# A change to a kernel

A Trainium2 kernel in raw Bass. Each change is traced through the code before it is run; then its result is given, and at the end why.

## The inputs

From the reference program:

~~~python
D_MODEL = 1024
BATCH = 1
SEQ = 512
DEPTH = 1
D_FF = 2816
A_WIDTH = 512
A_GROUPS = 8
A_GROUP_DIM = A_WIDTH // A_GROUPS
CHUNK = 128
B_HEADS = 8
B_QK_DIM = 64
B_V_DIM = 2 * B_QK_DIM
B_WIDTH = B_HEADS * B_V_DIM
ROPE_THETA = 500000.0
ROT_DIM = B_QK_DIM // 4
Q_BLOCK = 128
NORM_EPS = 1e-6
LN_EPS = 1e-5
COL_SIZES = (D_MODEL, D_MODEL, 2 * A_WIDTH,
             B_HEADS * 2 * B_QK_DIM, B_HEADS * 2 * B_QK_DIM, B_WIDTH)
IN_COLS = sum(COL_SIZES)
COL_SPLITS = tuple(int(c) for c in np.cumsum(COL_SIZES)[:-1])
_first_inputs = first_inputs
_narrow_inputs = first_inputs
D_SSM = 512
SSM_GROUP = 16
N_SSM_GROUPS = D_SSM // SSM_GROUP
SSM_STATE = 64
D_ATTN = D_MODEL - D_SSM
HEAD_DIM = 64
N_Q_HEADS = D_ATTN // HEAD_DIM
N_KV_HEADS = 2
Q_PER_KV = N_Q_HEADS // N_KV_HEADS
KV_DIM = N_KV_HEADS * HEAD_DIM
D_IN = D_SSM + D_ATTN + 2 * KV_DIM
WINDOW = 128
BLOCK = 128
N_BUCKETS = 32
MAX_DISTANCE = 128
CONV_WIDTH = 3
N_MOD = 6
EPS = 1e-6
NEG_INF = -1e30
def setup_inputs(seed=0):
    out = dict(first_inputs(seed))
    for name, value in second_inputs(seed + 1).items():
        if name != "x":
            out[name + "_2"] = value
    return out
def setup_inputs(seed=0):
    import zlib
    import numpy as np
    out = dict(_drawn_inputs(seed))
    spreads = {}
    factors = {'a_ln_gain': 4.415,
     'a_ln_bias': 4.485,
     'b_lambda_q1': 53.12,
     'norm1_w_2': 4.799,
     'lam_re_2': 64.0,
     'lam_im_2': 38.496,
     'log_dt_2': 45.56,
     'ssm_b_re_2': 48.976,
     'ssm_b_im_2': 52.64,
     'ssm_c_re_2': 53.52,
     'ssm_c_im_2': 51.296,
     'b_glu_2': 8.0,
     'q_norm_w_2': 8.0,
     'k_norm_w_2': 8.0,
     'sinks_2': 189.535,
     'out_norm_ssm_2': 6.604,
     'out_norm_attn_2': 6.439,
     'norm2_w_2': 4.353,
     'conv_b_2': 8.0}
    for name, (base, spread) in spreads.items():
        noise = np.random.default_rng([zlib.crc32(name.encode()), seed]).standard_normal(out[name].shape)
        drawn = base * np.exp(spread * noise) if base else spread * noise
        out[name] = jnp.asarray(drawn.astype(out[name].dtype))
    for name, factor in factors.items():
        out[name] = (out[name] * factor).astype(out[name].dtype)
    return out
~~~

## The kernel

This version passes the check below. Parts that the changes do not touch are left out, as marked.

~~~python
import math
from contextlib import ExitStack
import numpy as np
import concourse.bass as bass
from concourse import mybir
F32 = mybir.dt.float32
F32R = mybir.dt.float32r
I32 = mybir.dt.int32
ALU = mybir.AluOpType
ACT = mybir.ActivationFunctionType
AX = mybir.AxisListType
P = 128
T = 512
TB = T // P
# ... lines 15 to 17 left out
KF = FF // P
A_W = 512
A_G = 8
HEADS = 8
# ... lines 22 to 74 left out
ROW_COUNTS = tuple(max(a + n for t, a, n in ROWS.values() if t == tile) for tile in range(3))
class Steps:
    def __init__(self, engine, semaphore):
        self.engine, self.semaphore, self.n = engine, semaphore, 0
# ... lines 79 to 82 left out
def build(nc, inp, rel_onehot, out, last="ffn3"):
# ... lines 84 to 89 left out
    with ExitStack() as ctx:
# ... lines 91 to 93 left out
        def S(name):
            if name not in sems:
                sems[name] = ctx.enter_context(nc.semaphore(name))
            return sems[name]
        B = [ctx.enter_context(nc.psum_tensor(f"bank{i}", [P, T], F32)) for i in range(8)]
# ... lines 99 to 102 left out
        tmp = sb("tmp", [P, 6, T])
        rstd = sb("rstd", [P, T])
        ident = sb("ident", [P, P])
# ... lines 106 to 109 left out
        stat = sb("stat", [P, 96])
# ... lines 111 to 136 left out
        h_hi, h_lo, o_tok, yb_hi, yb_lo, rot, sc_a, sc_v, sc_p = overlay(
            2 * KD,
            (0, "h_hi", [P, KD, T], F32R), (KD, "h_lo", [P, KD, T], F32R),
            (0, "o_tok", [P, TB, D], F32), (0, "yb_hi", [P, KD, T], F32R), (KD, "yb_lo", [P, KD, T], F32R),
# ... lines 141 to 153 left out
        vg, u_g, ya_hi, ya_lo, qT, kT, vtok, ga, gb, aT, m_hi, m_lo, ln_g, ln_b, wsT, ws_in, bs, qk_raw0, qk_raw1 = overlay(
# ... lines 155 to 157 left out
            (12, "qT", [P, HEADS, T], F32), (20, "kT", [P, HEADS, T], F32), (28, "vtok", [P, TB, D], F32),
            (36, "ga", [P, KD, T], F32),
            (0, "gb", [P, KD, T], F32), (8, "aT", [P, 2, T], F32),
# ... lines 161 to 166 left out
        (u2, q2T, k2T, v2, bbT, cT, yat, b_in, bb, c_in, bd, bias, hank, k2_dup, q_sq, k_sq, pT, prob,
         z, z_hi, z_lo) = overlay(
# ... lines 169 to 173 left out
            (36, "bd", [P, NS, P], F32), (40, "bias", [P, NQ, 2 * P], F32), (28, "hank", [P, NQ, 2 * P], F32),
# ... lines 175 to 185 left out
        def sw_cols(first, u):
            return stat[:, first + 4 * (u % 2):first + 4 * (u % 2) + 4]
# ... lines 188 to 214 left out
        UNITS = [(h, i) for h in range(HEADS) for i in range(TB)]
# ... lines 216 to 296 left out
        def _(pool):
            done = Steps(pool, S("pool_done"))
            done(pool.memset(ones[:], 1.0))
            done(pool.memset(ident[:], 0.0))
            done(pool.memset(causal[:], 0.0))
            done(pool.affine_select(out=ident[:], in_=ident[:], compare_op=ALU.not_equal, fill=1.0, base=0,
# ... lines 303 to 347 left out
        def _(act):
            done = Steps(act, S("act_done"))
            def split(n, i=None):
# ... lines 351 to 360 left out
                act.copy(w_hi[i % 2][:], w_raw[i % 2][:]).then_inc(S("w_hi_done"), 1)
            def norm(name, tiles, ready, count, shift=None, hi=None, width=D):
# ... lines 363 to 370 left out
                act.activation(rstd[:], B[7][:], ACT.Sqrt, scale=1.0 / width, bias=eps_col).then_inc(S("norm_root"), 1)
                for k in range(count):
                    act.wait_ge(S("norm_h"), at + k + 1)
                    source = tmp[:, 2 + k % 4, :]
                    if shift is None:
                        act.copy(hi[:, k, :], source).then_inc(S("norm_hi"), 1)
                    else:
                        act.activation(hi[:, k, :], source, ACT.Identity, bias=shift(k)).then_inc(S("norm_hi"), 1)
            def rotations(st):
# ... lines 380 to 384 left out
                act.activation(rot_cs[:, 0, :], rot_abs[:], ACT.Sin, scale=-TWO_PI, bias=half_pi_col).then_inc(S("rot_made"), 1)
                act.wait_ge(S("rot_made"), st * 2 + 2)
                act.dma_start(rot_dram[:, bass.ds(st, 1)].rearrange("w s p t -> p (w s) t"), rot_cs[:]).then_inc(S("rot_stored"), 16)
            def swiglu(name):
                base = BASE[name]
                for start, stop, _, rots in PHASES[name]:
                    if not rots:
                        act.wait_ge(S("rot_stored"), 16 * (BESIDE_AT[name] + BESIDE_STEPS + 1))
                    with act.Fori(start, stop) as i:
# ... lines 394 to 401 left out
                        for t in range(2):
                            act.wait_ge(S("hid"), i * 2 + (HID[name] + t + 3))
                            act.copy(hid_hi[:, bass.ds(i * 2 + t, 1), :], tmp[:, 2 + t:3 + t, :]).then_inc(S("hid_hi"), 1)
# ... lines 405 to 446 left out
            for half in range(2):
                own = slice(64 * half, 64 * half + 64)
                act.activation(s5[own, 2, :], log_dt[own, half::2], ACT.Exp).then_inc(S("prep_a"), 1)
            act.wait_ge(S("prep_v"), 1)
            act.activation(small[:, 10:12], small[:, 8:10], ACT.Exp).then_inc(S("prep_a"), 1)
            act.wait_ge(S("prep_v"), 2)
            act.activation(s5[:, 3, :], s5[:, 15, :], ACT.Exp).then_inc(S("prep_a"), 1)
            act.wait_ge(S("prep_v"), 3)
            for angle, sine, cosine in ((s5[:, 4, :], s5[:, 6, :], s5[:, 7, :]), (ang[:, 0], sin_t[:], cos_t[:])):
                act.activation(sine, angle, ACT.Sin).then_inc(S("prep_a"), 1)
                done(act.activation(cosine, angle, ACT.Abs))
                act.activation(cosine, cosine, ACT.Sin, scale=-1.0, bias=half_pi_col).then_inc(S("prep_a"), 1)
# ... lines 459 to 461 left out
            if "mixer" in stages:
# ... lines 463 to 469 left out
                norm("nm", x, lambda eng, k: wait_x(eng, "ffn1", k), KD)
                def tokens(name, evacuate):
                    n = PART[name][0]
                    split(n + 2)
                    for b in range(TB):
                        if b == TB - 1:
                            split(n + 3)
                        act.wait_ge(S("pe_done"), used(n + 1, b + 1))
                        evacuate(b)
                def features(name, evacuate):
                    n, panels, _ = PART[name]
                    for i in range(panels):
                        for t in range(2):
                            if t == 1:
                                split(n + i + 2)
                            act.wait_ge(S("pe_done"), used(n + i, 2 * t + 2))
                            evacuate(2 * i + t)
                tokens("v_gm", lambda b: act.activation(vg[:, b, :], B[b][:], ACT.Gelu).then_inc(S("v_gm_out"), 1))
                features("u_gm", lambda t: act.activation(u_g[:, t, :], bank_of(t)[:], ACT.Gelu).then_inc(S("u_gm_out"), 1))
                act.wait_ge(S("ln_var"), 1)
                act.activation(stat[:, 40:44], stat[:, 36:40], ACT.Sqrt, bias=ln_eps_col).then_inc(S("ln_root"), 1)
                def turned(j):
                    dst = (qT, kT)[j // 2]
                    for f in range(4):
                        act.wait_ge(S("qk_t"), 4 * j + f + 1)
                        act.copy(dst[:, 4 * (j % 2) + f, :], B[4 + f % 2][:]).then_inc(S("qk_t_out"), 1)
                for j in range(4):
                    raw = qk_raw[j % 2]
                    if j >= 2:
                        act.wait_ge(S("qk_t"), 4 * (j - 1))
                    tokens(f"qk{j}", lambda b: act.copy(raw[:, b, :], B[b][:]).then_inc(S(f"qk{j}_out"), 1))
                    act.wait_ge(S(f"qk{j}_out"), TB)
                    if j:
                        act.wait_ge(S("qk_done"), j)
                    act.activation(tmp[:, 0:4, :], raw[:], ACT.Square).then_inc(S("qk_sq"), 1)
                    act.wait_ge(S("qk_ssq"), j + 1)
                    act.activation(stat[:, 0:32], stat[:, 0:32], ACT.Sqrt, scale=1.0 / QK, bias=eps_col).then_inc(S("qk_root"), 1)
                    if j == 1:
                        for f in range(2):
                            act.wait_ge(S("ws_t"), f + 1)
                            act.copy(wsT[:, 4 * f:4 * f + 4, :], B[6 + f][:].rearrange("p (g t) -> p g t", g=4)).then_inc(S("ws_t_out"), 1)
                        for f in range(4):
                            act.wait_ge(S("ya_h"), 2 * f + 2)
                            act.copy(ya_hi[:, f, :], tmp[:, 4 + f % 2, :]).then_inc(S("ya_hi_out"), 1)
                    if j:
                        turned(j - 1)
                for g in range(2):
                    if g == 0:
                        act.wait_ge(S("ya_h"), 8)
                    tokens(f"v{g}", lambda b: act.copy(vtok[:, b, g * T:(g + 1) * T], B[b][:]).then_inc(S(f"v{g}_out"), 1))
                    if g == 0:
                        turned(3)
                features("g_a", lambda t: act.activation(ga[:, t, :], bank_of(t)[:], ACT.Sigmoid).then_inc(S("g_a_out"), 1))
                for i in range(2):
                    split(PART["a_proj"][0] + i + 2)
                features("g_b", lambda t: act.activation(gb[:, t, :], bank_of(t)[:], ACT.Sigmoid).then_inc(S("g_b_out"), 1))
                def soft(u):
                    h, i = UNITS[u]
# ... lines 528 to 557 stand in the diff
                    act.wait_ge(S("yb_h"), h + 1)
                    act.copy(yb_hi[:, h, :], tmp[:, h % 4, :]).then_inc(S("yb_hi_out"), 1)
                def parts(name, evacuate=None):
                    n, panels, outs = PART[name]
                    for i in range(panels):
                        split(n + i + 2)
                        if evacuate:
                            for t in range(outs // panels):
                                evacuate(i * outs // panels + t)
                def m_hi_out(t):
                    act.wait_ge(S("m_h"), t + 1)
                    act.copy(m_hi[:, t, :], tmp[:, t % 4, :]).then_inc(S("m_hi_out"), 1)
                parts("b_proj", m_hi_out)
                parts("w_out")
            if "ffn2" in stages:
                norm("n2", x, lambda eng, k: wait_x(eng, "mixer", k), KD)
                swiglu("ffn2")
                down("ffn2")
            if "mix2" in stages:
                s5_b = [inp[f"ssm_b_{part}_2"].rearrange("o (s two) n h -> (two n) (o s) h", two=2) for part in ("re", "im")]
                wait_x(act, "ffn2", KD - 1)
                for i in range(2):
                    act.dma_start(b_in[:, i], s5_b[i]).then_inc(S("s5_landed"), 16)
                    c_v = inp[f"ssm_c_{('re', 'im')[i]}_2"].rearrange("o (c g) h n -> (g h) (o c) n", c=4)
                    for twice in range(2):
                        act.dma_start(c_in[:, i, :, twice, :], c_v).then_inc(S("s5_landed"), 16)
                act.wait_ge(S("band_stored"), 16)
                act.dma_start(hank[:], bass.AP(band_dram, 0, [[1, P], [BAND, NQ], [1, 2 * P]])).then_inc(S("hank_landed"), 16)
                act.wait_ge(S("mod_made"), 2)
                norm("p1", x, lambda eng, k: wait_x(eng, "ffn2", k), KD, shift=lambda k: mod[:, k:k + 1])
                n = PART["u2"][0]
                for i in range(2):
                    for t in range(2):
                        if t == 1:
                            split(n + i + 2)
                        act.wait_ge(S("pe_done"), used(n + i, 2 * t + 2))
                        act.copy(u2[:, 2 * i + t, :], bank_of(2 * i + t)[:]).then_inc(S("u2_out"), 1)
                for g in range(4):
                    act.wait_ge(S("bias_flipped"), g + 1)
                    act.copy(bias[:, 2 * g:2 * g + 2, :], B[4 + g][:].rearrange("p (h k) -> p h k", h=2)).then_inc(S("bias_out"), 1)
                for g in range(8):
                    act.wait_ge(S("bb_t"), g + 1)
                    act.copy(bbT[:, g // 4, 4 * (g % 4):4 * (g % 4) + 4, :],
                             B[4 + g % 2][:].rearrange("p (s c) -> p s c", s=4)).then_inc(S("bb_t_out"), 1)
                n = PART["q2"][0]
                split(n + 2)
                for b in range(TB):
                    if b == TB - 1:
                        split(n + 3)
                    act.wait_ge(S("pe_done"), used(n + 1, b + 1))
                    act.copy(q2_raw[:, b, :], B[b][:]).then_inc(S("q2_out"), 1)
                act.wait_ge(S("q2_out"), TB)
                act.activation(q_sq[:], q2_raw[:], ACT.Square).then_inc(S("qk2_sq"), 1)
                n = PART["kv2"][0]
                for b in range(TB):
                    act.wait_ge(S("pe_done"), used(n, b + 1))
                    act.copy(k2_raw[:, b, :], B[b][:, 0:NKV * QK]).then_inc(S("k2_out"), 1)
                    for twice in range(2):
                        act.copy(v2[:, b, :, twice, :], B[b][:, NKV * QK:2 * NKV * QK].rearrange("p (n d) -> p n d", n=NKV)).then_inc(S("v2_out"), 1)
# ... lines 617 to 620 left out
                act.activation(stat[:, 0:40], stat[:, 0:40], ACT.Sqrt, scale=1.0 / QK, bias=eps_col).then_inc(S("qk2_root"), 1)
                for f in range(6):
                    act.wait_ge(S("qk2_t"), f + 1)
                    dst = q2T[:, f, :] if f < 4 else k2T[:, f - 4, :]
                    act.copy(dst, B[4 + f % 2][:]).then_inc(S("qk2_t_out"), 1)
                def sw_exp(u):
# ... lines 627 to 629 left out
                    for h in range(4):
                        p = prob[:, u % 2, h, lo:]
                        act.activation(p, p, ACT.Exp, bias=sw_cols(48, u)[:, h:h + 1], accum_out=sw_cols(56, u)[:, h:h + 1]).then_inc(S("sw_exp"), 1)
                    act.activation(sw_cols(64, u), sw_cols(64, u), ACT.Exp).then_inc(S("sw_exp"), 1)
                def sw_turned(u):
                    if u >= 2:
                        act.wait_ge(S("sw_pv"), u - 1)
                    for i, kb in enumerate(SW_BLOCKS[u]):
                        act.wait_ge(S("sw_t"), SW_BEFORE[u] + i + 1)
                        act.copy(pT[:, u % 2, kb, :], B[5 + kb][:]).then_inc(S("sw_t_out"), 1)
                def sw_out(u):
# ... lines 641 to 643 left out
                    for half in range(2):
                        rows_of = slice(64 * half, 64 * half + 64)
                        act.copy(yat[rows_of, 2 * n:2 * n + 2, b * P:(b + 1) * P], o[rows_of, :, half, :]).then_inc(S("sw_out"), 1)
# ... lines 647 to 655 left out
                for t in range(4):
                    act.wait_ge(S("z_out"), t + 1)
                    act.copy(z_hi[:, t, :], z[:, t, :]).then_inc(S("z_hi_out"), 1)
                n = PART["glu"][0]
                split(n + 2)
                for t in range(4):
                    act.wait_ge(S("pe_done"), used(n, t + 1))
                    act.activation(tmp[:, 4 + t % 2, :] if t < 2 else tmp[:, t, :], bank_of(t)[:], ACT.Sigmoid, bias=col("b_glu_2", t)).then_inc(S("glu_gate"), 1)
# ... lines 664 to 667 left out
            if "ffn3" in stages:
                norm("p2", x, lambda eng, k: wait_x(eng, "mix2", k), KD, shift=lambda k: mod[:, 24 + k:25 + k])
                base = BASE["ffn3"]
                with act.Fori(0, GU_STEPS) as i:
                    for half in range(2):
                        split(i * 2 + (base + 2 + half), base + half)
                        for t in range(2):
                            act.wait_ge(S("pe_done"), i * 8 + (4 * base + 4 * half + 2 * t + 2))
                            act.wait_ge(S("hid"), i * 2 + (HID["ffn3"] + t + 1))
                            act.activation(tmp[:, 2 * half + t, :], B[2 * half + t][:], ACT.Identity,
                                           scale=col_at("conv_w_2:2", i * 2, KF * half + t),
                                           bias=col_at("conv_b_2", i * 2, KF * half + t)).then_inc(S("ffn3_own"), 1)
# ... lines 680 to 682 left out
                    for t in range(2):
                        act.wait_ge(S("hid"), i * 2 + (HID["ffn3"] + t + 3))
                        act.copy(hid_hi[:, bass.ds(i * 2 + t, 1), :], tmp[:, 4 + t:5 + t, :]).then_inc(S("hid_hi"), 1)
                down("ffn3")
            for b in range(TB):
                act.wait_ge(S("out_t"), 2 * b + 2)
                act.copy(x_in[:, b, T:D], B[4 + (2 * b + 1) % 4][:]).then_inc(S("out_turned1"), 1)
        @block.vector
        def _(dve):
# ... lines 692 to 700 left out
            def norm(name, tiles, count, gain, shift=None, hi=None, lo=None):
# ... lines 702 to 704 left out
                done(dve.reciprocal(rstd[:], rstd[:]))
# ... lines 706 to 813 left out
            for i in range(2):
                done(dve.tensor_tensor(lam_in[:, 2 * i, :], lam_in[:, 2 * i, :], lam_in[:, 2 * i + 1, :], ALU.mult))
                ins = dve.tensor_reduce(small[:, 8 + i:9 + i], lam_in[:, 2 * i, :], AX.X, ALU.add)
# ... lines 817 to 841 left out
            posf = stat[:, 0:TB]
# ... lines 843 to 858 left out
            done(dve.reciprocal(tv, tv))
# ... lines 860 to 869 left out
            if "mixer" in stages:
# ... lines 871 to 882 left out
                dve.tensor_copy(stat[:, 36:40], tmp[:, 5, 1:2 * TB:2]).then_inc(S("ln_var"), 1)
                part_splits("u_gm")
                dve.wait_ge(S("ln_root"), 1)
                done(dve.reciprocal(stat[:, 40:44], stat[:, 40:44]))
                dve.wait_ge(S("ln_landed"), 32)
                for b in range(TB):
                    done(dve.tensor_scalar(vg[:, b, :], vg[:, b, :], tmp[:, 5, 2 * b:2 * b + 1], stat[:, 40 + b:41 + b],
                                           ALU.subtract, ALU.mult))
                    done(dve.tensor_tensor(vg[:, b, :], vg[:, b, :], ln_g[:], ALU.mult))
                    dve.tensor_tensor(vg[:, b, :], vg[:, b, :], ln_b[:], ALU.add).then_inc(S("ln_out"), 1)
                def heads(j):
                    raw = qk_raw[j % 2][:].rearrange("p b (h d) -> p (b h) d", d=QK)
                    n = TB * HEADS
                    dve.wait_ge(S("qk_sq"), j + 1)
                    dve.tensor_reduce(stat[:, 0:n], tmp[:, 0:4, :].rearrange("p b (h d) -> p (b h) d", d=QK), AX.X, ALU.add).then_inc(S("qk_ssq"), 1)
                    dve.wait_ge(S("qk_root"), j + 1)
                    done(dve.reciprocal(stat[:, 0:n], stat[:, 0:n]))
                    done(dve.tensor_tensor(raw, raw, spread(stat[:, 0:n], [P, n, QK]), ALU.mult))
                    done(dve.tensor_tensor(raw, raw, gains[:, j // 2:j // 2 + 1, :].to_broadcast([P, n, QK]), ALU.mult))
                    raw4 = qk_raw[j % 2][:].rearrange("p b (h d) -> p b h d", d=QK)
                    r1, r2 = raw4[:, :, :, 0:ROT], raw4[:, :, :, ROT:2 * ROT]
                    shape = [P, TB, HEADS, ROT]
                    cos_b, sin_b = (a[:].unsqueeze(2).to_broadcast(shape) for a in (cos_t, sin_t))
                    t = [tmp[:, 0, 256 * (i % 2):256 * (i % 2) + 256] if i < 2 else tmp[:, 1, 256 * (i % 2):256 * (i % 2) + 256] for i in range(4)]
                    t = [a.rearrange("p (b h d) -> p b h d", b=TB, h=HEADS) for a in t]
                    dve.wait_ge(S("qk_ssq"), j + 1)
                    done(dve.tensor_tensor(t[0], r1, cos_b, ALU.mult))
                    done(dve.tensor_tensor(t[1], r2, sin_b, ALU.mult))
                    done(dve.tensor_tensor(t[2], r2, cos_b, ALU.mult))
                    done(dve.tensor_tensor(t[3], r1, sin_b, ALU.mult))
                    done(dve.tensor_tensor(r1, t[0], t[1], ALU.subtract))
                    dve.tensor_tensor(r2, t[2], t[3], ALU.add).then_inc(S("qk_done"), 1)
                def gmlp():
                    dve.wait_ge(S("bs_landed"), 32)
                    dve.wait_ge(S("u_gm_out"), 4)
                    for f in range(4):
                        y = tmp[:, 4 + f % 2, :]
                        dve.wait_ge(S("f_done"), f + 1)
                        dve.tensor_tensor(y.rearrange("p (c t) -> p c t", c=TB), B[6 + f % 2][:].rearrange("p (c t) -> p c t", c=TB),
                                          bs[:, f:f + 1, :].to_broadcast([P, TB, P]), ALU.add).then_inc(S("ya_h"), 1)
                        dve.wait_ge(S("ya_h"), 2 * f + 1)
                        dve.tensor_tensor(y, y, u_g[:, f, :], ALU.mult).then_inc(S("ya_h"), 1)
                        dve.wait_ge(S("ya_hi_out"), f + 1)
                        dve.tensor_tensor(ya_lo[:, f, :], y, ya_hi[:, f, :].bitcast(F32), ALU.subtract).then_inc(S("ya_split"), 1)
                for j in range(4):
                    part_splits(f"qk{j}")
                    heads(j)
                    if j == 1:
                        gmlp()
                part_splits("v0")
                part_splits("v1")
                part_splits("g_a")
                n = PART["a_proj"][0]
                for i in range(2):
                    for t in range(4):
                        dve.wait_ge(S("pe_done"), used(n + i, t + 1))
                        g = ga[:, 4 * i + t, :]
                        dve.wait_ge(S("g_a_out"), 4 * i + t + 1)
                        dve.tensor_tensor(g, g, bank_of(t)[:], ALU.mult).then_inc(S("a_proj_out"), 1)
                    split(n + i + 2)
# ... lines 943 to 959 stand in the diff
                    a = tmp[:, 4 + s, :keys]
                    dve.tensor_scalar(a, tmp[:, 2 * s, :keys], r[:, 0:1], None, ALU.mult).then_inc(S("at_a"), 1)
# ... lines 962 to 971 stand in the diff
                    o = o_tok[:, i, :].rearrange("p (h d) -> p h d", h=HEADS)
                    dve.tensor_tensor(o, o, spread(stat[:, 16 + i * HEADS:16 + (i + 1) * HEADS], [P, HEADS, P]), ALU.mult).then_inc(S("o_scaled"), 1)
                dve.wait_ge(S("yb_t"), HEADS)
                for h in range(HEADS + 1):
                    if h < HEADS:
                        if h >= 4:
                            dve.wait_ge(S("yb_split"), h - 3)
                        dve.tensor_scalar(tmp[:, h % 4, :], B[h][:], col("b_subln", 0), 1.0 - LAM_INIT, ALU.mult, ALU.mult).then_inc(S("yb_h"), 1)
                    if h:
                        dve.wait_ge(S("yb_hi_out"), h)
                        dve.tensor_tensor(yb_lo[:, h - 1, :], tmp[:, (h - 1) % 4, :], yb_hi[:, h - 1, :].bitcast(F32), ALU.subtract).then_inc(S("yb_split"), 1)
                n, panels, _ = PART["b_proj"]
                for i in range(panels):
                    for t in range(2 * i, 2 * i + 2):
                        y = tmp[:, t % 4, :]
                        dve.wait_ge(S("pe_done"), used(n + i, 2 * (t % 2) + 2))
                        if t >= 4:
                            dve.wait_ge(S("m_split"), t - 3)
                        dve.tensor_tensor(y, gb[:, t, :], bank_of(t)[:], ALU.mult).then_inc(S("b_proj_out"), 1)
                        dve.wait_ge(S("b_proj_out"), t + 1)
                        dve.tensor_tensor(y, y, ga[:, t, :], ALU.add).then_inc(S("m_h"), 1)
                    split(n + i + 2)
                    for t in range(2 * i, 2 * i + 2):
                        dve.wait_ge(S("m_hi_out"), t + 1)
                        dve.tensor_tensor(m_lo[:, t, :], tmp[:, t % 4, :], m_hi[:, t, :].bitcast(F32), ALU.subtract).then_inc(S("m_split"), 1)
                n, panels, _ = PART["w_out"]
                for i in range(panels):
                    for t in range(2 * i, 2 * i + 2):
                        dve.wait_ge(S("pe_done"), used(n + i, 2 * (t % 2) + 2))
                        dve.tensor_tensor(x[:, t, :], x[:, t, :], bank_of(t)[:], ALU.add).then_inc(S("mixer_x"), 1)
                    split(n + i + 2)
            if "ffn2" in stages:
                norm("n2", x, KD, lambda k: col("ffn2_norm", k))
                swiglu("ffn2")
                down("ffn2", lambda j, t: 0.5)
            if "mix2" in stages:
                dve.wait_ge(S("mod_made"), 2)
                for i, name in enumerate(("norm1_w_2", "norm2_w_2")):
                    at = 8 + 24 * i
                    done(dve.scalar_tensor_tensor(gain2[:, i, :], mod[:, at:at + 8], 1.0, cols(name), ALU.add, ALU.mult))
                norm("p1", x, KD, lambda k: gain2[:, 0, k:k + 1], lambda k: mod[:, k:k + 1])
                n, panels, _ = PART["u2"]
                for i in range(panels):
                    split(n + i + 2)
                dve.wait_ge(S("s5_landed"), 96)
                shape = [P, NS, SG]
                f_re_b, f_im_b = (s5[:, row, :].unsqueeze(2).to_broadcast(shape) for row in (11, 12))
                t = [tmp[:, 4, 256 * i:256 * i + 256].rearrange("p (s h) -> p s h", s=NS) for i in range(2)]
                for part, (first, second, op) in enumerate(((0, 1, ALU.subtract), (1, 0, ALU.add))):
                    done(dve.tensor_tensor(t[0], b_in[:, first], f_re_b, ALU.mult))
                    done(dve.tensor_tensor(t[1], b_in[:, second], f_im_b, ALU.mult))
                    done(dve.tensor_tensor(bb[:, part], t[0], t[1], op))
                for part in range(2):
                    if part:
                        dve.wait_ge(S("bb_t"), 4)
                    done(dve.memset(bd[:], 0.0))
                    for s4 in range(4):
# ... lines 1029 to 1045 left out
                dve.tensor_reduce(stat[:, 0:32], q_sq[:].rearrange("p b (h d) -> p (b h) d", d=QK), AX.X, ALU.add).then_inc(S("qk2_ssq"), 1)
                dve.wait_ge(S("qk2_sq"), 2)
                dve.tensor_reduce(stat[:, 32:40], k_sq[:].rearrange("p b (h d) -> p (b h) d", d=QK), AX.X, ALU.add).then_inc(S("qk2_ssq"), 1)
                split(PART["kv2"][0] + 2)
                dve.wait_ge(S("qk2_root"), 1)
                done(dve.reciprocal(stat[:, 0:40], stat[:, 0:40]))
                q_v = q2_raw[:].rearrange("p b (h d) -> p (b h) d", d=QK)
                k_v = k2_raw[:].rearrange("p b (h d) -> p (b h) d", d=QK)
                done(dve.tensor_tensor(q_v, q_v, spread(stat[:, 0:32], [P, 32, QK]), ALU.mult))
                dve.tensor_tensor(q_v, q_v, gains[:, 2:3, :].to_broadcast([P, 32, QK]), ALU.mult).then_inc(S("qk2_made"), 1)
                done(dve.tensor_tensor(k_v, k_v, spread(stat[:, 32:40], [P, 8, QK]), ALU.mult))
# ... lines 1057 to 1059 left out
                def sw_max(u):
# ... lines 1061 to 1067 left out
                    for odd in range(2):
                        first = 4 * n + odd
                        dve.wait_ge(S("sw_s"), 2 * u + odd + 1)
                        dve.tensor_tensor(p[:, odd:odd + 3:2, lo:], B[5 + odd][:].rearrange("p (h k) -> p h k", h=2)[:, :, lo:],
                                          bias[:, first:first + 3:2, lo:], ALU.add).then_inc(S("sw_read"), 1)
                    sinks = sink[:, 4 * n:4 * n + 4]
                    dve.wait_ge(S("sw_read"), 2 * u + 2)
                    done(dve.tensor_reduce(sw_cols(72, u), p[:, :, lo:], AX.X, ALU.max))
# ... lines 1076 to 1078 left out
                def sw_scale(u):
# ... lines 1080 to 1083 left out
                    done(dve.reciprocal(sw_cols(80, u), sw_cols(80, u)))
# ... lines 1085 to 1167 left out
        def _(pe):
            def products(out_ap, terms, first=True, last=True):
                for i, (stationary, moving) in enumerate(terms):
                    mm = pe.matmul(out_ap, stationary, moving, start=first and i == 0, stop=last and i == len(terms) - 1)
                return mm
# ... lines 1173 to 1189 left out
            def stream(out_ap, terms, total, first=True, last=True):
                for i, (stationary, moving) in enumerate(terms):
                    mm = pe.matmul(out_ap, stationary, moving, start=first and i == 0, stop=last and i == total - 1)
                return mm
# ... lines 1194 to 1199 left out
            def gate_up(name, h_name, free):
                base = BASE[name]
                for start, stop, mods, _ in PHASES.get(name, ((0, GU_STEPS, False, False),)):
                    with pe.Fori(start, stop) as i:
# ... lines 1204 to 1209 left out
                        if mods:
                            pe.wait_ge(S("mod_step"), i * KD + (KD * (BESIDE_AT[name] + 1) + MOD_SLOTS))
                            for s4 in range(4):
                                mm = pe.matmul(B[6][:, bass.ds(i * 4 + s4, 1)], mod_acc[:, s4 * P:(s4 + 1) * P], ones[:, 0:1], start=True, stop=True)
                            mm.then_inc(S("mod_acc_free"), 1)
            def down(name):
# ... lines 1216 to 1220 left out
                with pe.Fori(0, 2) as j:
                    for c in range(8):
# ... lines 1223 to 1227 left out
                        for t in range(2):
                            terms = feature_terms(base + c, kn, PC, t * P, hid_hi, hid_lo, None, k0)
                            mm = stream(B[c // 4 * 2 + t][:], terms, 3 * kn, c % 4 == 0, c % 4 == 3)
                            if c % 4 == 3:
                                mm.then_inc(S("pe_done"), 2)
                        if c % 4 < 3:
                            mm.then_inc(S("pe_done"), 4)
            pe.sem_inc(S("mod_acc_free"), 1)
            pe.wait_ge(S("pool_done"), 5)
            for k in range(KD):
# ... lines 1238 to 1240 left out
                for b in range(TB):
                    mm = pe.transpose(B[4 + k % 4][:, b * P:(b + 1) * P], x_in[:, b, k * P:(k + 1) * P], ident[:])
                mm.then_inc(S("x_t"), 1)
                if k == 3:
                    pe.wait_ge(S("rows_landed"), 16 * len(ROWS))
                    for tile in range(3):
                        n = ROW_COUNTS[tile]
                        pe.transpose(B[0][:, tile * P:tile * P + n], rows[0:n, tile, :], ident[0:n, 0:n]).then_inc(S("rows_t"), 1)
# ... lines 1249 to 1262 left out
            if "mixer" in stages:
# ... lines 1264 to 1270 left out
                def tokens(name, before, first=False):
                    n = PART[name][0]
                    for half in range(2):
                        pe.wait_ge(S("w_split"), n + half + 1)
                        for b in range(TB):
                            if half == 0 and before:
                                pe.wait_ge(S(before[0]), before[1] - 3 + b)
                            mm = stream(B[b][:], token_terms(n + half, 4, T, b, h_hi, h_lo,
                                                             (lambda i: pe.wait_ge(S("norm_split"), NORM["nm"] + 4 * half + i + 1)) if first and b == 0 else None, 4 * half),
                                        12, half == 0, half == 1)
                            if half:
                                mm.then_inc(S("pe_done"), 1)
                        if half == 0:
                            mm.then_inc(S("pe_done"), 4)
                def features(name, evac, before, hi, lo, wait=None):
                    n, panels, outs = PART[name]
                    for t in range(outs):
                        i, per = divmod(t, outs // panels)
                        if per == 0:
                            pe.wait_ge(S("w_split"), n + i + 1)
                        if t >= 4:
                            pe.wait_ge(S(evac), t - 3)
                        elif before:
                            pe.wait_ge(S(before[0]), before[1] - 3 + t)
                        k, c = (4, T) if outs // panels == 4 else (KD, PC)
                        stream(bank_of(t)[:], feature_terms(n + i, k, c, per * P, hi, lo, wait if t == 0 else None), 3 * k)\
                            .then_inc(S("pe_done"), 4 // (outs // panels))
                def turn(j):
                    pe.wait_ge(S("qk_done"), j + 1)
                    for f in range(4):
                        if 4 * j + f >= 2:
                            pe.wait_ge(S("qk_t_out"), 4 * j + f - 1)
                        for b in range(TB):
                            mm = pe.transpose(B[4 + f % 2][:, b * P:(b + 1) * P], qk_raw[j % 2][:, b, f * P:(f + 1) * P], ident[:])
                        mm.then_inc(S("qk_t"), 1)
                tokens("v_gm", None, True)
                features("u_gm", "u_gm_out", ("v_gm_out", 4), h_hi, h_lo)
                tokens("qk0", ("u_gm_out", 4))
                tokens("qk1", ("qk0_out", 4))
                pe.wait_ge(S("mod_made"), 1)
                pe.wait_ge(S("ws_masked"), 1)
                for f in range(2):
                    for g in range(4):
                        mm = pe.transpose(B[6 + f][:, g * P:(g + 1) * P], ws_in[:, 4 * f + g, :], ident[:])
                    mm.then_inc(S("ws_t"), 1)
                pe.wait_ge(S("ws_t_out"), 2)
                pe.wait_ge(S("ln_out"), TB)
                for f in range(4):
                    if f >= 2:
                        pe.wait_ge(S("ya_h"), 2 * (f - 1))
                    for half in range(2):
                        g = 2 * f + half
                        for c in range(TB):
                            mm = pe.matmul(B[6 + f % 2][64 * half:64 * half + 64, c * P:(c + 1) * P],
                                           vg[:, c, g * 64:(g + 1) * 64], wsT[:, g, :], start=True, stop=True)
                    mm.then_inc(S("f_done"), 1)
                turn(0)
                tokens("qk2", ("qk1_out", 4))
                turn(1)
                tokens("qk3", ("qk2_out", 4))
                turn(2)
                tokens("v0", ("qk3_out", 4))
                turn(3)
                tokens("v1", ("v0_out", 4))
                features("g_a", "g_a_out", ("v1_out", 4), h_hi, h_lo)
                features("a_proj", "a_proj_out", ("g_a_out", 8), ya_hi, ya_lo, lambda k: pe.wait_ge(S("ya_split"), k + 1))
# ... lines 1337 to 1377 stand in the diff
                    for b in range(TB):
                        mm = pe.transpose(B[h][:, b * P:(b + 1) * P], o_tok[:, b, h * P:(h + 1) * P], ident[:])
                    mm.then_inc(S("yb_t"), 1)
                pe.wait_ge(S("yb_h"), HEADS)
                features("b_proj", "b_proj_out", None, yb_hi, yb_lo, lambda k: pe.wait_ge(S("yb_split"), k + 1))
                features("w_out", "mixer_x", ("b_proj_out", 8), m_hi, m_lo, lambda k: pe.wait_ge(S("m_split"), k + 1))
            if "ffn2" in stages:
                wait_x(pe, "mixer", KD - 1)
                norm("n2", KD)
                gate_up("ffn2", "n2", silu_free("ffn2"))
                down("ffn2")
            if "mix2" in stages:
                wait_x(pe, "ffn2", KD - 1)
                pe.wait_ge(S("mod_made"), 2)
                norm("p1", KD)
                features("u2", "u2_out", None, h_hi, h_lo, ready("p1"))
                pe.wait_ge(S("hank_landed"), 16)
                pe.wait_ge(S("flip_made"), 1)
                for g in range(4):
                    pe.matmul(B[4 + g][:], causal[:], hank[:, 2 * g:2 * g + 2, :], start=True, stop=True).then_inc(S("bias_flipped"), 1)
                pe.wait_ge(S("bias_out"), 4)
                pe.wait_ge(S("s5_landed"), 96)
                for part in range(2):
                    for c in range(4):
                        mm = pe.transpose(B[6 + part][:, c * P:(c + 1) * P], c_in[:, part, c].rearrange("p w n -> p (w n)"), ident[:])
                    mm.then_inc(S("c_t"), 1)
                for g in range(8):
                    if g % 4 == 0:
                        pe.wait_ge(S("bd_made"), 8 * (g // 4 + 1))
                    if g >= 2:
                        pe.wait_ge(S("bb_t_out"), g - 1)
                    for i in range(4):
                        mm = pe.transpose(B[4 + g % 2][:, i * P:(i + 1) * P], bd[:, 4 * (g % 4) + i, :], ident[:])
                    mm.then_inc(S("bb_t"), 1)
                tokens("q2", ("u2_out", 4))
                n = PART["kv2"][0]
                pe.wait_ge(S("w_split"), n + 1)
                for b in range(TB):
                    pe.wait_ge(S("q2_out"), b + 1)
                    stream(B[b][:, 0:PC], token_terms(n, KD, PC, b, h_hi, h_lo), 3 * KD).then_inc(S("pe_done"), 1)
                for f in range(6):
                    if f == 0:
                        pe.wait_ge(S("qk2_made"), 1)
                        pe.wait_ge(S("bb_t_out"), 8)
                    if f == 4:
                        pe.wait_ge(S("qk2_made"), 3)
                    if f >= 2:
                        pe.wait_ge(S("qk2_t_out"), f - 1)
                    for b in range(TB):
                        source = q2_raw[:, b, f * P:(f + 1) * P] if f < 4 else k2_dup[:, b, f - 4].rearrange("p w d -> p (w d)")
                        mm = pe.transpose(B[4 + f % 2][:, b * P:(b + 1) * P], source, ident[:])
                    mm.then_inc(S("qk2_t"), 1)
                pe.wait_ge(S("v2_out"), 8)
                pe.wait_ge(S("k2_out"), TB)
                pe.wait_ge(S("c_out"), 16)
                pe.wait_ge(S("qk2_t_out"), 6)
                def sw_scores(u):
                    b, n = SW_UNITS[u]
# ... lines 1436 to 1438 left out
                    for slot in range(2):
                        for odd in range(2):
                            half = slice(64 * odd, 64 * odd + 64)
                            mm = pe.matmul(B[5 + odd][:, slot * 2 * P + lo:(slot + 1) * 2 * P], q2T[half, 2 * n + slot, b * P:(b + 1) * P],
                                           k2T[half, n, (b - 1) * P + lo:(b + 1) * P], start=True, stop=True)
                            if slot:
                                mm.then_inc(S("sw_s"), 1)
                def sw_turn(u):
                    pe.wait_ge(S("sw_p"), u + 1)
                    for kb in SW_BLOCKS[u]:
                        for h in range(4):
                            mm = pe.transpose(B[5 + kb][:, h * P:(h + 1) * P], prob[:, u % 2, h, kb * P:(kb + 1) * P], ident[:])
                        mm.then_inc(S("sw_t"), 1)
                def sw_values(u):
# ... lines 1453 to 1456 left out
                    products(B[7][:], [(v2[:, b - 1 + kb, n].rearrange("p w d -> p (w d)"), pT[:, u % 2, kb, :]) for kb in SW_BLOCKS[u]])\
# ... lines 1458 to 1464 left out
                def outputs(st):
# ... lines 1466 to 1469 left out
                    products(B[4][:], [(cT[:, i % 2, st, :], scan_product(st, i)) for i in SCAN_TERMS],
# ... lines 1471 to 1495 left out
            for b in range(TB):
                for half in range(2):
# ... lines 1498 to 1500 left out
                    for k in range(4):
                        mm = pe.transpose(B[4 + (2 * b + half) % 4][:, k * P:(k + 1) * P], x[:, 4 * half + k, b * P:(b + 1) * P], ident[:])
                    mm.then_inc(S("out_t"), 1)
# ... lines 1504 to 1537 left out
~~~

## The check

Each version is built for the chip and then run in the instruction-level simulator with its race detector on. The run must end, and the outputs must be finite and agree with the reference within bounds. A version can fail by a data race, a semaphore race, a deadlock, NaN or inf, wrong values, a read of memory that it has not written, or a refusal by the build. The simulator fills memory that was never written with NaN and refuses most reads of bytes that still belong to an earlier tile.

## Change 1, to the kernel above

~~~diff
--- before.py
+++ after.py
@@ -528,30 +528,32 @@
                     keys = (i + 1) * P
                     s = u % 2
                     for m in range(2):
+                        bank = 2 * (u % 3) + m
                         act.wait_ge(S("at_max"), 2 * u + m + 1)
                         if u >= 2:
                             act.wait_ge(S("at_a"), 2 * (u - 1))
-                        act.activation(tmp[:, 2 * s + m, :keys], B[2 * s + m][:, :keys], ACT.Exp,
-                                       bias=stat[:, 2 * s + m:2 * s + m + 1],
-                                       accum_out=stat[:, 4 + 2 * s + m:5 + 2 * s + m]).then_inc(S("at_exp"), 1)
+                        act.activation(tmp[:, 2 * s + m, :keys], B[bank][:, :keys], ACT.Exp, bias=stat[:, bank:bank + 1],
+                                       accum_out=stat[:, 6 + 2 * s + m:7 + 2 * s + m]).then_inc(S("at_exp"), 1)
                 def a_turned(u):
                     keys = (UNITS[u][1] + 1) * P
                     act.wait_ge(S("at_t"), u + 1)
                     if u >= 2:
                         act.wait_ge(S("at_pv"), u - 1)
-                    act.copy(aT[:, u % 2, :keys], B[4 + u % 2][:, :keys]).then_inc(S("at_t_out"), 1)
+                    act.copy(aT[:, u % 2, :keys], B[6][:, :keys]).then_inc(S("at_t_out"), 1)
                 def o_out(u):
                     h, i = UNITS[u]
                     act.wait_ge(S("at_pv"), u + 1)
-                    done(act.copy(o_tok[:, i, h * P:(h + 1) * P], B[6 + u % 2][:, 0:P]))
+                    done(act.copy(o_tok[:, i, h * P:(h + 1) * P], B[7][:, 0:P]))
                     act.activation(rstd[:, 0:P], o_tok[:, i, h * P:(h + 1) * P], ACT.Square,
                                    accum_out=stat[:, 16 + i * HEADS + h:17 + i * HEADS + h]).then_inc(S("at_o"), 1)
-                for u in range(len(UNITS) + 1):
-                    if u < len(UNITS):
-                        soft(u)
-                    if u >= 1:
-                        a_turned(u - 1)
+                soft(0)
+                for u in range(len(UNITS)):
+                    if u + 1 < len(UNITS):
+                        soft(u + 1)
+                    a_turned(u)
+                    if u:
                         o_out(u - 1)
+                o_out(len(UNITS) - 1)
                 act.wait_ge(S("at_o"), len(UNITS))
                 act.activation(stat[:, 16:48], stat[:, 16:48], ACT.Sqrt, scale=1.0 / P, bias=eps_col).then_inc(S("at_root"), 1)
                 for h in range(HEADS):
@@ -943,17 +945,17 @@
                 part_splits("g_b")
                 def row_max(u):
                     keys = (UNITS[u][1] + 1) * P
-                    s = u % 2
                     for m in range(2):
+                        bank = 2 * (u % 3) + m
                         dve.wait_ge(S("at_s"), 2 * u + m + 1)
-                        dve.tensor_reduce(stat[:, 2 * s + m:2 * s + m + 1], B[2 * s + m][:, :keys], AX.X, ALU.max,
+                        dve.tensor_reduce(stat[:, bank:bank + 1], B[bank][:, :keys], AX.X, ALU.max,
                                           negate=True).then_inc(S("at_max"), 1)
                 def differ(u):
                     keys = (UNITS[u][1] + 1) * P
                     s = u % 2
-                    r = stat[:, 8 + 2 * s:10 + 2 * s]
+                    r = stat[:, 10 + 2 * s:12 + 2 * s]
                     dve.wait_ge(S("at_exp"), 2 * u + 2)
-                    done(dve.reciprocal(r, stat[:, 4 + 2 * s:6 + 2 * s]))
+                    done(dve.reciprocal(r, stat[:, 6 + 2 * s:8 + 2 * s]))
                     done(dve.tensor_tensor(r[:, 1:2], r[:, 1:2], neg_lam, ALU.mult))
                     if u >= 2:
                         dve.wait_ge(S("at_t"), u - 1)
@@ -962,10 +964,11 @@
                     dve.wait_ge(S("at_a"), 2 * u + 1)
                     dve.scalar_tensor_tensor(a, tmp[:, 2 * s + 1, :keys], r[:, 1:2], a, ALU.mult, ALU.add).then_inc(S("at_a"), 1)
                 row_max(0)
+                row_max(1)
                 for u in range(len(UNITS)):
-                    if u + 1 < len(UNITS):
-                        row_max(u + 1)
                     differ(u)
+                    if u + 2 < len(UNITS):
+                        row_max(u + 2)
                 dve.wait_ge(S("at_root"), 1)
                 done(dve.reciprocal(stat[:, 16:48], stat[:, 16:48]))
                 for i in range(TB):
@@ -1337,41 +1340,43 @@
                 features("g_b", "g_b_out", ("a_proj_out", 8), h_hi, h_lo)
                 def scores(u):
                     h, i = UNITS[u]
-                    s = u % 2
                     keys = (i + 1) * P
                     if u == 0:
                         pe.wait_ge(S("g_b_out"), 8)
                         pe.wait_ge(S("qk_t_out"), 16)
-                    if u >= 2:
-                        pe.wait_ge(S("at_exp"), 2 * (u - 1))
+                    if u >= 3:
+                        pe.wait_ge(S("at_exp"), 2 * (u - 2))
                     for m in range(2):
                         half = slice(64 * m, 64 * m + 64)
-                        bank = B[2 * s + m]
+                        bank = B[2 * (u % 3) + m]
                         pe.matmul(bank[:, :keys], qT[half, h, i * P:(i + 1) * P], kT[half, h, :keys], start=True, stop=False)
                         pe.matmul(bank[:, i * P:keys], ident[:], causal[:], start=False, stop=True).then_inc(S("at_s"), 1)
                 def weigh(u):
                     h, i = UNITS[u]
                     s = u % 2
                     pe.wait_ge(S("at_a"), 2 * u + 2)
-                    if u >= 2:
-                        pe.wait_ge(S("at_t_out"), u - 1)
+                    if u:
+                        pe.wait_ge(S("at_t_out"), u)
                     for j in range(i + 1):
-                        mm = pe.transpose(B[4 + s][:, j * P:(j + 1) * P], tmp[:, 4 + s, j * P:(j + 1) * P], ident[:])
+                        mm = pe.transpose(B[6][:, j * P:(j + 1) * P], tmp[:, 4 + s, j * P:(j + 1) * P], ident[:])
                     mm.then_inc(S("at_t"), 1)
                 def values(u):
                     h, i = UNITS[u]
                     s = u % 2
                     pe.wait_ge(S("at_t_out"), u + 1)
-                    if u >= 2:
-                        pe.wait_ge(S("at_o"), u - 1)
-                    products(B[6 + s][:, 0:P], [(aT[:, s, j * P:(j + 1) * P], vtok[:, j, h * P:(h + 1) * P])
+                    if u:
+                        pe.wait_ge(S("at_o"), u)
+                    products(B[7][:, 0:P], [(aT[:, s, j * P:(j + 1) * P], vtok[:, j, h * P:(h + 1) * P])
                                                 for j in range(i + 1)]).then_inc(S("at_pv"), 1)
                 scores(0)
+                scores(1)
                 for u in range(len(UNITS)):
-                    if u + 1 < len(UNITS):
-                        scores(u + 1)
+                    if u + 2 < len(UNITS):
+                        scores(u + 2)
                     weigh(u)
-                    values(u)
+                    if u:
+                        values(u - 1)
+                values(len(UNITS) - 1)
                 pe.wait_ge(S("at_o"), len(UNITS))
                 pe.wait_ge(S("o_scaled"), TB)
                 for h in range(HEADS):
~~~

### Trace

1. The hunks in order.
   - ACT `soft`: score bank becomes `2 * (u % 3) + m`, bias column `bank`, sum column `6 + 2 * s + m`.
   - ACT `a_turned` reads B[6]; `o_out` reads B[7]; the ACT loop becomes soft(u+1), a_turned(u), o_out(u-1), with an o_out tail.
   - DVE `row_max`: three-slot banks and stat columns 0..5.
   - DVE `differ`: r at columns 10..13, sums at 6..9; row_max now runs two units ahead.
   - PE `scores`: three slots, wait `at_exp` 2(u-2) from u=3. `weigh`: B[6], `at_t_out` u. `values`: B[7], `at_o` u, one unit late; scores run two ahead.

2. Stat layout. Max columns are 0..5, sums 6+2s+m = 6..9, r = 10..11 or 12..13, and the sums of squares start at 16. Nothing overlaps. Columns 0:32 were last used by `heads(3)`, whose reads precede row_max(0) on the DVE. ACT's first sum write waits `at_max`, raised after those reads. Each column is written before it is read: bias by row_max, sums by `accum_out`, r by the reciprocal. This closes.

3. Can scores(u) overwrite a bank still being read? Scores(0), (1), (2) take banks 0-1, 2-3, 4-5. Scores(3) returns to 0-1 and waits `at_exp` >= 2, which is both exps of unit 0. Scores(17) uses banks 4-5 (17 % 3 = 2), last held by unit 14, and waits for 30, meaning units 0..14. Scores(31) uses 2-3, held by unit 28, and waits for 58, units 0..28. Each exp waited on `at_max` for its own half, so the DVE's read of that bank has also ended. The counts cover both readers.

4. First use of banks 4 and 5 by scores(2). It has no wait of its own, but scores(0) on the same PE queue waited `qk_t_out` 16, which covers every ACT copy out of B[4 + f % 2]. `g_b_out` 8 covers the last feature outputs. For B[6], the earlier occupant is the `f_done` matmul, read by DVE in `gmlp`; the PE passed `ya_split` in a_proj after those reads. B[7] has the same cover.

5. Can row_max(u+2) overwrite a bias column exp(u-1) still reads? Row_max(3) writes columns 0 and 1, read by exp(0). It waits `at_s` 7 and 8, raised by scores(3), which waited `at_exp` 2. For unit 31, columns 2 and 3 were read by exp(28), covered by 58. The chain closes transitively.

6. tmp and sum columns, still two-slot. Exp(u) writes tmp[2s+m] and columns 6+2s+m after `at_a` >= 2(u-1), so differ(0..u-2) has finished: for u=2, 2; for u=31, 60. Differ(u) overwrites tmp[4+s] after `at_t` >= u-1, so weigh(u-2) has read it. Its r columns were last read by differ(u-2)'s final op; exp(u) waited for that `at_a`, and differ(u) waits `at_exp` 2u+2, so that order also holds by semaphore.

7. B[6], now single. Weigh(u) writes after `at_t_out` >= u, meaning a_turned(0..u-1) has copied out: weigh(1) needs 1, weigh(31) needs 31. a_turned(u) reads after `at_t` u+1, raised on the last transpose, and the Trainium skill states that matmuls complete in program order. No other engine touches B[6] between those two waits.

8. B[7], now single. Values(u) waits `at_o` >= u, so o_out(0..u-1) is over. `at_o` is raised by the Square, which follows the `done` copy that reads B[7] on the same ACT queue. The Trainium skill says ScalarE's queue is strict FIFO, and the Square reads what that copy wrote. Values(1) needs 1, values(31) needs 31. aT slot u%2: a_turned(u) waits `at_pv` >= u-1, covering values(u-2). Values(u-1) reads the other slot. Closed.

9. Does the reordering make a cycle? Queues at the start:
   - PE: s0, s1, s2, w0, s3, w1, v0, s4, w2, v1.
   - DVE: m0, m1, d0, m2, d1, m3, d2.
   - ACT: e0, e1, t0, e2, t1, o0, e3, t2, o1.

   e0 and e1 need m0 and m1. d0 needs e0. w0 needs d0. t0 needs w0. s3 needs e0. m2 needs s2 and follows d0; e2 needs m2 and `at_a` 2. d1 needs e1; w1 needs d1 and t0. t1 needs w1 and e2 ahead of it, neither of which needs t1. v0 needs t0; o0 needs v0, which PE issues right after w1. m3 needs s3. e3 needs m3 and d1. t2 needs w2 and `at_pv` 1, which is v0. v1 needs t1 and o0.

10. A middle trip, u=16. PE s18 needs exps through unit 15, w16 needs d16 and t15, v15 needs t15 and o14. ACT e17 needs m17, which follows d15 and needs s17 from PE's previous trip; t16 needs w16 and v14; o15 needs v15. DVE d16 needs e16 and w14. Every dependency points to an earlier trip or an earlier item. The last trip has no scores; w31 and v30 run, then v31 after t31 and o30. ACT does t31, o30, o31. Totals are 64 on `at_s`, `at_max`, `at_exp` and `at_a`, and 32 on `at_t`, `at_t_out`, `at_pv` and `at_o`. No cycle appears.

11. Could a wait be met by the wrong increment? Each of `at_s`, `at_t`, `at_pv` comes from PE alone, `at_max` and `at_a` from DVE, `at_exp`, `at_t_out`, `at_o` from ACT, each in unit order. The reorder keeps each series in order, and row_max ahead of differ does not mix semaphores. `done` on ACT counts its own semaphore, still once per o_out.

12. Handover. The final `at_o` 32 and `o_scaled` waits precede the B[h] transposes over all eight banks. The last exp reads of B[0..5], t31's read of B[6] and o31's read of B[7] all precede that count on ACT. Row_max reads precede the exps.

13. Operand legality: the bank slices, stat slices and matmul shapes are as wide as before; each output stays within one 512-column bank, and start/stop flags are unchanged, so the two-matmul groups each own their bank.

14. The riskiest new access is the single B[7], written by values(u) against ACT's read in o_out(u-1); `pe.wait_ge(S("at_o"), u)` closes it. The values are computed from the same operands, so a pass is forecast.

Verdict before the run: it passes the check (chance of passing: 95 in 100).

### Result

The version passed the check.

## Why change 1 passed

A near version failed with a data race:

~~~text
PsumBankConflict: PSUM bank conflict (core 0): PE WRITE(bank7) and the earlier Activation READ(bank7) both use PSUM bank 7, partitions 0-31, and nothing orders them: the earlier instruction is Activation instruction #311 and engine PE is only synchronized with Activation instructions through #310.
Prior Instruction I-1476 : ACT TensorCopy wait:S[at_pv]>=1 out=[dt.float32@o_tok_set:[[4096, 128], [1, 128]]] in=[dt.float32@bank7_set:[[512, 128], [1, 128]]]  update:S[act_done]++1
[cut]
~~~

From that version to this one:

~~~diff
--- before.py
+++ after.py
@@ -544,5 +544,5 @@
                     h, i = UNITS[u]
                     act.wait_ge(S("at_pv"), u + 1)
-                    done(act.copy(o_tok[:, i, h * P:(h + 1) * P], B[7][:, u % 2 * P:(u % 2 + 1) * P]))
+                    done(act.copy(o_tok[:, i, h * P:(h + 1) * P], B[7][:, 0:P]))
                     act.activation(rstd[:, 0:P], o_tok[:, i, h * P:(h + 1) * P], ACT.Square,
                                    accum_out=stat[:, 16 + i * HEADS + h:17 + i * HEADS + h]).then_inc(S("at_o"), 1)
@@ -1365,7 +1365,7 @@
                     s = u % 2
                     pe.wait_ge(S("at_t_out"), u + 1)
-                    if u >= 2:
-                        pe.wait_ge(S("at_o"), u - 1)
-                    products(B[7][:, s * P:(s + 1) * P], [(aT[:, s, j * P:(j + 1) * P], vtok[:, j, h * P:(h + 1) * P])
+                    if u:
+                        pe.wait_ge(S("at_o"), u)
+                    products(B[7][:, 0:P], [(aT[:, s, j * P:(j + 1) * P], vtok[:, j, h * P:(h + 1) * P])
                                                 for j in range(i + 1)]).then_inc(S("at_pv"), 1)
                 scores(0)
~~~

The easiest place to break is the single `B[7]`. ACT issues `a_turned(u)` before `o_out(u - 1)`, and PE issues `values(u)` after its wait `at_t_out` >= u + 1. That wait covers `a_turned(u)` but not the `o_out(u - 1)` copy queued behind it. Only `pe.wait_ge(S("at_o"), u)` covers the copy, because `at_o` is raised by the Square that follows and reads what the copy wrote.

The near version wrote alternate 128-column slices, `B[7][:, s * P:(s + 1) * P]`, and waited `at_o` >= u - 1 only from u = 2. So `values(1)` had no wait on `o_out(0)`. The message names an ACT TensorCopy waiting `S[at_pv]>=1`, which is `o_out(0)` reading `bank7`, Activation #311, with PE synchronized only through #310. The PE write is likely `values(1)`, and #310 likely `a_turned(1)`; the message does not print either.

The rule is from the message: one PSUM bank, partitions 0-31, nothing ordering the two. The PSUM page agrees: two engines collide by bank and 32-partition quadrant, disjoint columns included. Separate column slices therefore give no protection. With the wait at u, the passing version is ordered for every unit from 1 to 31. A chip run of this version: not run.

The trace in hindsight. The forecast was right, for the right cause. Steps 8 and 14 decided it: `values(u)` waits `at_o` >= u, so `values(1)` needs 1 and `values(31)` needs 31, and each count includes the Square behind the copy that reads B[7]. The recounts hold: `at_exp` 30 before scores(17) and 58 before scores(31), `at_a` 60 before exp(31), totals of 64 and 32.

Step 4 rests on `bank_of`, whose body is left out, and steps 8 and 11 on the left-out body of `Steps`. The pass settles, for the simulator, the early use of banks 4 and 5 and the absence of a deadlock in the reordered queues.

To carry over. When a double-buffered PSUM bank is merged into one, check that the writer waits for the immediately preceding unit's reader, even where the two use different columns. A semaphore raised by an earlier instruction on the reader's queue does not cover a copy queued behind it.
